# A change to a kernel

A Trainium2 kernel in raw Bass. Each change is traced through the code before it is run; then its result is given, and at the end why.

## The inputs

From the reference program:

~~~python
D_MODEL = 1024
BATCH = 1
SEQ = 512
DEPTH = 1
NSA_HEADS = 16
NSA_KV_GROUPS = 4
NSA_Q_PER_GROUP = NSA_HEADS // NSA_KV_GROUPS
NSA_HEAD_DIM = 64
CMP_BLOCK = 32
CMP_STRIDE = 16
CMP_HIDDEN = 4 * NSA_HEAD_DIM
SEL_BLOCK = 64
SEL_TOPK = 8
WINDOW = 512
Q_BLOCK = 64
SSM_D_INNER = 2 * D_MODEL
SSM_HEAD_DIM = 64
SSM_HEADS = SSM_D_INNER // SSM_HEAD_DIM
SSM_GROUPS = 4
SSM_STATE = 128
SSM_CONV = 4
SSM_CHUNK = 128
FFN_HIDDEN = 2816
FFN_CONV = 3
Q_W = NSA_HEADS * NSA_HEAD_DIM
KV_W = NSA_KV_GROUPS * NSA_HEAD_DIM
NSA_GATE_W = 3 * NSA_HEADS
SSM_BC_W = SSM_GROUPS * SSM_STATE
SSM_XBC_W = SSM_D_INNER + 2 * SSM_BC_W
IN_SIZES = (Q_W, KV_W, KV_W, KV_W, KV_W, KV_W, KV_W, NSA_GATE_W, SSM_D_INNER, SSM_XBC_W, SSM_HEADS, D_MODEL, D_MODEL)
IN_W = Q_W + 6 * KV_W + NSA_GATE_W + SSM_D_INNER + SSM_XBC_W + SSM_HEADS + 2 * D_MODEL
EPS = 1e-6
NEG_INF = -1e30
kernel_name = 'hybrid_nsa_ssd_convglu_block'
~~~

The reference program's inputs, by name, type and shape:

~~~text
x: float32 [1, 512, 1024]
norm1_w: float32 [1, 1024]
w_in: float32 [1, 1024, 9808]
nsa_q_gain: float32 [1, 64]
nsa_k_gain: float32 [1, 3, 64]
cmp_pe_k: float32 [1, 32, 64]
cmp_pe_v: float32 [1, 32, 64]
cmp_wk1: float32 [1, 2048, 256]
cmp_wk2: float32 [1, 256, 64]
cmp_wv1: float32 [1, 2048, 256]
cmp_wv2: float32 [1, 256, 64]
ssm_conv_w: float32 [1, 4, 3072]
ssm_conv_b: float32 [1, 3072]
ssm_dt_bias: float32 [1, 32]
ssm_a_log: float32 [1, 32]
ssm_d: float32 [1, 32]
ssm_norm_w: float32 [1, 2048]
w_proj_a: float32 [1, 1024, 1024]
w_proj_b: float32 [1, 2048, 1024]
w_out: float32 [1, 1024, 1024]
norm2_w: float32 [1, 1024]
ffn_w_up: float32 [1, 1024, 5632]
ffn_conv_w: float32 [1, 3, 5632]
ffn_conv_b: float32 [1, 5632]
ffn_w_down: float32 [1, 2816, 1024]
~~~

## The kernel

This version passes the check below. Parts that the changes do not touch are left out, as marked.

~~~python
from contextlib import ExitStack
import concourse.bass as bass
from concourse import mybir
F32 = mybir.dt.float32
F32R = mybir.dt.float32r
I32 = mybir.dt.int32
ALU = mybir.AluOpType
ACT = mybir.ActivationFunctionType
AX = mybir.AxisListType
ds = bass.ds
P = 128
T = 512
NT = T // P
D = 1024
KD = D // P
G = 4
R = 4
DH = 64
# ... lines 19 to 29 left out
C_Q, C_KC, C_VC, C_KS, C_VS, C_KW, C_VW = 0, 1024, 1280, 1536, 1792, 2048, 2304
# ... lines 31 to 37 left out
GROUP_BLOCKS = 14
GATE_BLOCKS = 2 * KD
EARLY_GATES = 8
U_GRP = B_GRP = PRE_BLOCKS
# ... lines 42 to 47 left out
OB, OC, OQ, OZ, OX = 0, 1, 2, 6, 10
# ... lines 49 to 53 left out
    before = [v for v in range(u) if slot_of(v) == slot_of(u)]
# ... lines 55 to 65 left out
def program(nc, io, out, spill):
    with ExitStack() as ctx:
# ... lines 68 to 123 left out
        cw1 = [sb(f"cw1_{i}", [P, 16, 256], c=pre) for i in range(2)]
        cw2 = [sb(f"cw2_{i}", [P, 2, DH], c=pre) for i in range(2)]
# ... lines 126 to 199 left out
        tb = [bank("t0"), bank("t1")]
# ... lines 201 to 205 left out
        p_loaded, c_loaded, cst_ready, pe_added = (sem(n) for n in ("p_loaded", "c_loaded", "cst_ready", "pe_added"))
# ... lines 207 to 219 left out
        s_fill, s_rel, c_sub, c_exp, pc_ready = (sem(n) for n in (
            "s_fill", "s_rel", "c_sub", "c_exp", "pc_ready"))
# ... lines 222 to 243 left out
        K_BACK, K_CS, K_Y, K_CMP, K_XZ, K_BT, K_ST, K_YO = 0, 4, 5, 17, 43, 47, 49, 52
        K_UNIT = [9, 13, 19, 23, 27, 31, 35, 39]
        def tau_of(g, k):
            if g == 0:
                return TP + k - (4 if k >= K_Y + 4 else 0)
            return TP + g * TG - 4 + (k - K_Y if g == G else k)
# ... lines 250 to 262 left out
        def x_unit(g, q):
            if q >= 4:
                return U_GRP + GROUP_BLOCKS * g + (OB, OC)[q - 4]
            return X0_UNITS[q] if g == 0 else U_GRP + GROUP_BLOCKS * (g - 1) + OX + q
        def wide(t):
            return t[:, :, :].rearrange("p (a b) n -> p a (b n)", a=2)
        def rows_of(slot):
            cw, fw = io["ssm_conv_w"][0], io["ffn_conv_w"][0]
            return [((CW, cw.rearrange("w (b p) -> (w b) p", p=P), 96),
                     (CB_, io["ssm_conv_b"].rearrange("l (b p) -> (l b) p", p=P), 24)),
                    ((FW01, fw[0:2].rearrange("w (b p) -> (w b) p", p=P), 88),
                     (PEK, io["cmp_pe_k"][0].rearrange("(k a) d -> k (a d)", a=2), 16),
                     (PEV, io["cmp_pe_v"][0].rearrange("(k a) d -> k (a d)", a=2), 16)),
                    ((N1, io["norm1_w"].rearrange("l (b p) -> (l b) p", p=P), 8),
                     (N2, io["norm2_w"].rearrange("l (b p) -> (l b) p", p=P), 8),
                     (SN, io["ssm_norm_w"].rearrange("l (b p) -> (l b) p", p=P), 16),
                     (FW2, fw[2:3].rearrange("w (b p) -> (w b) p", p=P), 44),
                     (FBI, io["ffn_conv_b"].rearrange("l (b p) -> (l b) p", p=P), 44))][slot]
# ... lines 281 to 291 left out
        def w_in_cols(c, n=P):
            return io["w_in"][0, :, c:c + n] if isinstance(c, int) else io["w_in"][0, :, ds(c, n)]
        @block.sync
        def _(sp):
            def load(u, parts):
                if u >= 2:
                    sp.wait_ge(w_lo, u - 1)
                for dst, src in parts:
                    sp.dma_start(dst, src).then_inc(w_loaded[u % 2], 16)
            def halves(u, w):
                v, dst = w.rearrange("(k p) n -> p k n", p=P), wraw[u % 2]
                load(u, [(dst[:, 0:4, :], v[:, 0:4, :]), (dst[:, 4:8, :], v[:, 4:8, :])])
# ... lines 304 to 307 left out
            x_v = io["x"][0].rearrange("(i p) d -> p i d", p=P)
            for i in range(NT):
                sp.dma_start(xt[:, i, :], x_v[:, i, :]).then_inc(x_loaded[i], 16)
            sides(0, w_in_cols(C_GATE, 48), 48, w_in_cols(C_DT, 80), 80)
            halves(1, w_in_cols(C_KC))
            sp.wait_ge(prow_zero, 1)
            for slot in range(2):
                for r0, src, n in rows_of(slot):
                    sp.dma_start(prow[r0:r0 + n, slot, :], src).then_inc(p_loaded, 16)
            for half in range(2):
                cols = slice(DH * half, DH * (half + 1))
                sp.dma_start(prow[QG:QG + 1, 0, cols], io["nsa_q_gain"]).then_inc(p_loaded, 16)
                sp.dma_start(prow[KG:KG + 3, 0, cols], io["nsa_k_gain"][0]).then_inc(p_loaded, 16)
            for q, name in enumerate(("ssm_dt_bias", "ssm_a_log")):
                sp.dma_start(drow[:, q, :], io[name].broadcast_to((P, SH))).then_inc(p_loaded, 16)
# ... lines 323 to 334 stand in the diff
                k, v = ((C_KS, C_VS), (C_KW, C_VW))[b - 2]
                sides(u, w_in_cols(g * DH + k, DH), DH, w_in_cols(g * DH + v, DH), DH)
            def x_in(u, g, q):
                halves(u, w_in_cols(g * 512 + (C_X + P * q)))
            def gate_unit(s):
# ... lines 340 to 345 stand in the diff
            for q in range(1, 4):
                x_in(9 + q, 0, q)
            for g in range(G):
                u0 = U_GRP + GROUP_BLOCKS * g
                halves(u0 + OB, w_in_cols(g * P + C_B))
                halves(u0 + OC, w_in_cols(g * P + C_C))
                for b in range(4):
                    if g < G - 1:
                        qkv(u0 + OQ + b, g + 1, b)
                    else:
                        halves(u0 + OQ + b, w_in_cols(b * P + C_GA))
                for b in range(4):
                    halves(u0 + OZ + b, w_in_cols(g * 512 + (C_Z + P * b)))
                for q in range(4):
                    if g < G - 1:
                        x_in(u0 + OX + q, g + 1, q)
                    else:
                        halves(u0 + OX + q, w_in_cols((4 + q) * P + C_GA))
            for s in range(EARLY_GATES, EARLY_GATES + 5):
                gate_unit(s)
            def y_rows(i):
                sp.dma_start(yT[1][:, 4 * i:4 * i + 4, :].bitcast(F32),
                             spill[4 * i:4 * i + 4].rearrange("k p t -> p k t")).then_inc(y_loaded[i], 16)
            sp.wait_ge(bar[0], 3)
            for i in range(2):
                sp.wait_ge(o_stored[i], 16 * (G + 1))
            sp.wait_ge(z_stored, 64 * (G + 1))
# ... lines 373 to 378 left out
            for m in range(KD):
                for q in range(3):
                    if m == 0 and q == 1:
                        y_rows(5)
                    w = (io["w_proj_a"], io["w_proj_b"], io["w_proj_b"])[q][0, D * (q // 2):D * (q // 2 + 1), :]
                    halves(m * 3 + (U_MRG + q), w[:, m * P:(m + 1) * P])
# ... lines 385 to 387 left out
            def out_unit(q):
                wide_load(U_OUT + q, io["w_out"][0], q % 4, q // 4)
# ... lines 390 to 392 left out
            sp.wait_ge(bar[1], 3)
            for i in range(NT):
                sp.dma_start(xres[:, i, :], x_v[:, i, :]).then_inc(xr_loaded, 16)
# ... lines 396 to 399 left out
            for j in range(FB):
                for q in range(2):
                    halves(j * 2 + (U_UP + q), io["ffn_w_up"][0, :, j * P + F * q:j * P + F * q + P])
            out_v = out[0].rearrange("(i p) d -> p i d", p=P)
            def store(n):
                h, i = n // NT, n % NT
                sp.wait_ge(o_ready, n + 1)
                sp.dma_start(out_v[:, i, D // 2 * h:D // 2 * (h + 1)], otile[i][:, :]).then_inc(out_done[i], 16)
            for q in range(FB):
                wide_load(U_DN + q, io["ffn_w_down"][0], q % (FB // 2), q // (FB // 2))
# ... lines 410 to 413 left out
            for i in range(NT):
                sp.wait_ge(out_done[i], 32)
        CONSTS = 7
        @block.gpsimd
        def _(pool):
# ... lines 419 to 447 left out
            pool.wait_ge(c_loaded, 80)
            for g in range(G):
# ... lines 450 to 465 left out
                if g < G - 1:
# ... lines 467 to 470 left out
                    pool.wait_ge(t_fill, tau_of(g, K_YO + 1) + 1)
# ... lines 472 to 474 left out
        def _(pe):
# ... lines 476 to 478 left out
            def transposes(tau, par, pieces):
# ... lines 480 to 484 left out
            def ktile(par, slot, kk, movs, k, last):
                hi, lo = movs[0][:, k, :], movs[1][:, k, :]
                w, wl = whi[slot][:, kk, :], wlo[slot][:, kk, :]
                nc.tensor.matmul(gb[par][:, :], w, hi, start=k == 0, stop=False)
                nc.tensor.matmul(gb[par][:, :], w, lo, start=False, stop=False)
                return nc.tensor.matmul(gb[par][:, :], wl, hi, start=False, stop=last)
            def gemm(B, par, units, movs, between=None, rows_ready=(0, 0)):
# ... lines 492 to 494 left out
                for q, (u, n) in enumerate(units):
# ... lines 496 to 498 left out
                    for kk in range(n):
                        if between and k in between:
                            between[k]()
                        ins = ktile(par, slot_of(u), kk, movs, k, k == total - 1)
                        k += 1
                    ins.then_inc(mm_done, 1)
            def backs(e, g):
                tau = tau_of(g, K_BACK + e)
                par = tau % 2
                pe.wait_ge(tokn_ready, g * 4 + (e + 1))
                transposes(tau, par, [(tb[par][:, P * i:P * (i + 1)], tokn[e][:, i, :]) for i in range(NT)])
            def half_pair(u, h, between=None):
# ... lines 511 to 514 left out
                for t in range(2):
                    cols = slice(P * (2 * h + t), P * (2 * h + t + 1))
                    out_ = gb[u % 2][:, 256 * t:256 * (t + 1)].rearrange("p (a n) -> p a n", a=2)
                    for k in range(KD):
                        if between and (8 * t + k) % 2 == 0 and (8 * t + k) // 2 in between:
                            between[(8 * t + k) // 2]()
# ... lines 521 to 525 left out
            def start():
                def columns(k, tiles):
# ... lines 528 to 531 left out
                    for i in tiles:
                        last = nc.tensor.transpose(xT_banks[k][:, P * i:P * (i + 1)], xt[:, i, P * k:P * (k + 1)],
                                                   ident[:, :])
                    if NT - 1 in tiles:
                        last.then_inc(xT_fill, 1)
                for tiles in ((0, 1), (2, 3)):
                    for i in tiles:
                        pe.wait_ge(xn_ready[i], 1)
                    for k in range(KD - 1):
                        columns(k, tiles)
# ... lines 542 to 553 left out
            def block_of(u, between=None):
                gemm(u, u % 2, [(u, 8)], hT, between)
            pe.wait_ge(const_ready, CONSTS)
            pe.wait_ge(n_loaded, 16 * 5)
            transposes(0, 0, [(tb[0][:, 0:P], prow[:, 2, :])])
            start()
            pe.wait_ge(g_rel, 1)
            transposes(1, 1, [(tb[1][:, P * i:P * (i + 1)], small[:, P * i:P * (i + 1)]) for i in range(NT)])
            for b in range(2, 5):
                block_of(b)
            half_pair(5, 0)
            half_pair(6, 1)
            pe.wait_ge(pe_added, 4)
            pe.wait_ge(c_loaded, 64)
            fill(2)
            for q in range(2):
                for k in range(16):
                    src = (cst, cst2)[k // 8][q]
                    ins = nc.tensor.matmul(tb[0][0:NW, 256 * q:256 * (q + 1)],
                                           src[:, :, :].rearrange("p g n -> p (g n)")[:, k:k + 8 * NW - 7:8],
                                           cw1[q][:, k, :], start=k == 0, stop=k == 15)
            ins.then_inc(t_fill, 1)
            block_of(7)
            def hid_back():
                pe.wait_ge(hid_ready, 1)
                fill(3)
# ... lines 580 to 584 left out
            def second():
                pe.wait_ge(t_rel, 4)
                fill(4)
                for q in range(2):
                    for gg in range(G):
                        for m in range(2):
                            o = (q * G + gg) * DH
                            ins = nc.tensor.matmul(tb[0][0:NC, o:o + DH], hid[:, 2 * q + m, 32 * gg:32 * gg + NC],
                                                   cw2[q][:, m, :], start=m == 0, stop=m == 1)
# ... lines 594 to 598 left out
            for q, w in enumerate((tri_le, gt, ones)):
                ins = nc.tensor.matmul(tb[1][:, P * q:P * (q + 1)].rearrange("p (i h) -> p i h", i=NT), w[:, :],
                                       adt[:, :, :], start=True, stop=True)
            ins.then_inc(t_fill, 1)
            block_of(10)
            block_of(11)
            pe.wait_ge(kc_ready, 1)
            fill(6)
            for gg in range(G):
# ... lines 608 to 614 stand in the diff
                    return tau, tau % 2
                u0 = U_GRP + GROUP_BLOCKS * g
                def comp_scores(tiles):
                    pe.wait_ge(gcopy_ready, g + 1)
                    pe.wait_ge(r_lo, g * 6 + 8)
                    tau, par = T_(K_CS)
                    if tiles[0]:
                        fill(tau)
                    for i in tiles:
                        for r in range(R):
                            o = (i % 2 * R + r) * 64
                            ins = nc.tensor.matmul((tb[par] if i >= 2 else ob)[:, o:o + 64], qs[r][:, P * i:P * (i + 1)],
                                                   kcg[:, :, :].rearrange("p a c -> p (a c)"), start=True, stop=True)
                    if tiles[0]:
# ... lines 629 to 631 left out
                def scores(n):
                    r, br = n // 2, n % 2
                    for q, (bk, tiles) in enumerate(((s0, (3,)), (s1, (2,)), (s2, (1, 0)))):
                        if n:
                            pe.wait_ge(s_rel, g * SG + (3 * (n - 1) + q + 1))
                        for i in tiles:
# ... lines 638 to 643 left out
                def weighted_values(n):
# ... lines 645 to 650 left out
                    for j in range(NT):
                        pe.wait_ge(t_rel, tau_of(g, K_UNIT[n] + j) + 1)
# ... lines 653 to 657 left out
                    if br:
                        pe.wait_ge(vcg_ready, g + 1)
                        pe.wait_ge(t_rel, tau_of(g, K_CMP + 1) + 1)
# ... lines 661 to 663 left out
                    ins.then_inc(pv_done, 1)
                def first_scores():
                    pe.wait_ge(r_lo, g * 6 + 5)
                    pe.wait_ge(pc_copied, 1)
                    scores(0)
                def y_transposes(gy, bs):
                    pe.wait_ge(yn_ready, gy * 4 + 4)
                    for b in bs:
                        tau = tau_of(gy + 1, K_Y + b)
# ... lines 673 to 679 stand in the diff
                    r, br = n // 2, n % 2
                    if 0 < n < 7:
                        scores(n + 1)
                    def comp_transposes():
                        pe.wait_ge(pc_ready, g + 1)
                        for q in range(2):
                            tau, par = T_(K_CMP + q)
                            transposes(tau, par, [(tb[par][:, P * i:P * (i + 1)],
                                                   cs[:, 2 * q + i, :, :].rearrange("p r c -> p (r c)"))
                                                  for i in range(2)])
                    def p_transposes(js):
                        pe.wait_ge(p_ready, g * 8 + (n + 1))
                        for j in js:
                            tau, par = T_(K_UNIT[n] + j)
                            transposes(tau, par, [(tb[par][:, P * (i - j):P * (i - j + 1)],
                                                   prob[n % 2][:, off[i] + P * j:off[i] + P * (j + 1)])
                                                  for i in range(j, NT)])
                    at = {0: (2, 5), 7: (5, 7)}.get(n, (3, 6))
# ... lines 698 to 703 stand in the diff
                    if u in PAIRS or u - 1 in PAIRS:
                        half_pair(u, n % 2, between)
                    else:
                        block_of(u, between)
                def xz_transposes(c):
                    pe.wait_ge(xc_ready, g * 2 + 1)
                    tau, par = T_(K_XZ + c)
                    transposes(tau, par, [(tb[par][:, P * b:P * (b + 1)], xcx[:, b, P * c:P * (c + 1)])
                                          for b in range(4)])
                block_of(u0 + OX, {2: lambda: weighted_values(7), 3: lambda: xz_transposes(0), 4: lambda: xz_transposes(1),
# ... lines 714 to 725 left out
                for q in range(2):
                    tau, par = T_(K_BT + q)
                    transposes(tau, par, [(tb[par][:, P * c:P * (c + 1)], xbc[:, 0, P * (2 * q + c):P * (2 * q + c + 1)])
# ... lines 729 to 733 left out
                def states(c):
                    tau, par = T_(K_ST + c)
                    pe.wait_ge(t_rel, tau_of(g, K_BT + 1) + 1)
                    pe.wait_ge(xdt_ready, g * 4 + (c + 2))
                    fill(tau)
                    nc.tensor.matmul(tb[par][:, :], Bt[:, c, :], xdt2[:, c, :], start=True, stop=True).then_inc(t_fill, 1)
                block_of(u0 + OX + 1, {1: lambda: seg(0), 2: lambda: states(0), 3: lambda: seg(1), 4: lambda: states(1),
                                       6: lambda: states(2)})
                def step(k):
                    c = k // 2
                    yb = (ob, s0)[c % 2]
                    if k == 0:
                        pe.wait_ge(o_fold, g * R + R)
                    if k == 2:
                        pe.wait_ge(s_rel, g * SG + SG)
                    if k >= 4 and k % 2 == 0:
                        pe.wait_ge(yz_ready, g * 4 + (c - 1))
                    pe.wait_ge(m_ready, g * 8 + (k + 1))
                    for h in range(4):
                        e = 4 * (k % 2) + h
                        ins = nc.tensor.matmul(yb[:, DH * e:DH * (e + 1)], Ldec[k % 2][:, h, :],
                                               xdt[:, c, DH * e:DH * (e + 1)], start=e == 0, stop=e == SE - 1)
                    ins.then_inc(ymm, 1)
                    if k < 6:
                        seg(k + 2)
                    if k % 2 == 1 and k < 7:
                        cc = c + 1
                        tau, par = T_(K_YO + c)
                        pe.wait_ge(state_ready, g * 3 + cc)
                        fill(tau)
# ... lines 764 to 775 stand in the diff
            pe.drain().then_inc(bar[0], 1)
            ya = [y[:, 0:8, :] for y in yT]
            yb_ = [y[:, 8:24, :] for y in yT]
            for b in range(2, GATE_BLOCKS - EARLY_GATES):
                block_of(U_GAT + b)
            for m2 in range(KD // 2):
                for j in range(2):
                    def U(q):
                        return m2 * 6 + (U_MRG + 3 * j + q), 8
# ... lines 785 to 850 left out
        def _(act):
# ... lines 852 to 887 left out
            nc.scalar.activation(spt[5][:, 0, :], drow[:, 1, :], ACT.Exp).then_inc(ea_log, 1)
# ... lines 889 to 904 left out
            def evac_x(g, q):
                u = x_unit(g, q)
                act.wait_ge(mm_done, u + 1)
                if g:
                    act.wait_ge(conv_done, 6 * g)
                nc.scalar.activation(raw_tile(q), gb[u % 2][:, :], ACT.Copy).then_inc(g_rel, 1)
                hi(u + 3)
# ... lines 912 to 938 left out
            nc.scalar.activation(spt[1][:, :, :], spt[1][:, :, :], ACT.Exp).then_inc(sp_exp, 1)
# ... lines 940 to 948 left out
            evac_x(0, 0)
# ... lines 950 to 957 left out
            nc.scalar.activation(dec[:, :, :, :].rearrange("p q i h -> p (q i h)"), tb[1][:, 0:384], ACT.Exp).then_inc(t_rel, 1)
            evac_x(0, 1)
            evac_x(0, 2)
# ... lines 961 to 984 left out
            def y_back_out(g):
                act.wait_ge(t_rel, tau_of(g + 1, K_Y))
                for b in range(4):
                    tau = tau_of(g + 1, K_Y + b)
# ... lines 989 to 999 left out
            for g in range(G):
                u0 = U_GRP + GROUP_BLOCKS * g
                def T_(k):
                    tau = tau_of(g, k)
                    return tau, tau % 2
# ... lines 1005 to 1008 left out
                def evac_z(n):
                    u, h, half = u0 + OQ + n, n % 2, n // 2 - 2
# ... lines 1011 to 1014 left out
                def evac_mid(n):
                    if n == 0:
                        act.wait_ge(v_lo, g * 2 + 2)
                    if n >= 4:
                        evac_z(n)
                    elif g < G - 1:
                        evac_tokens(u0 + OQ + n, n % 2, n >= 2)
                    else:
                        evac_gate(u0 + OQ + n, gate_tile(n))
                def evac_late(q):
                    if g < G - 1:
                        evac_x(g + 1, q)
# ... lines 1027 to 1035 stand in the diff
                                             scale=pcol[:, 0, gain:gain + 1]).then_inc(r_hi, 1)
                    else:
                        r = 0 if e == 0 else 2
# ... lines 1039 to 1046 stand in the diff
                if g == 0:
                    head_bias(0, 0)
                heads_high(2)
                heads_high(3)
                evac_x(g, 4)
                if g == 0:
                    value_high(0)
                    value_high(1)
                    comp_bias(0)
# ... lines 1056 to 1065 left out
                def exps(n, tiles=(3, 2, 1, 0)):
                    for i in tiles:
                        act.wait_ge(s_rel, g * SG + (3 * n + {3: 0, 2: 1, 1: 2, 0: 2}[i] + 1))
                        o, w = off[i], P * (i + 1)
                        nc.scalar.activation(prob[n % 2][:, o:o + w], sneg[n % 2][:, o:o + w], ACT.Exp, scale=-1.0,
# ... lines 1071 to 1074 left out
                        act.wait_ge(adt_split, 1)
                    if k >= 2:
                        act.wait_ge(seg_fill, g * 8 + (k - 1))
                    for h in range(4):
                        e = g * SE + 4 * (k % 2) + h
                        ins_ = nc.scalar.activation(amask_lo[k % 2][:, h, :], tri_le[:, :], ACT.Copy,
                                                    scale=adtr[:, 1, k // 2, e:e + 1].bitcast(F32))
                    ins_.then_inc(am_lo, 1)
                exps(0)
# ... lines 1084 to 1093 stand in the diff
                        nc.scalar.activation(xcx[:, :, :], xcx[:, :, :], ACT.Silu).then_inc(xc_ready, 1)
                    if n in (2, 4, 6):
                        out_half(n // 2 - 1)
                    if n == 5:
                        o_out(0)
                    if n % 2 == 0 and 0 < n < 6:
                        head_bias(g, n // 2 + 1)
                    for j in range(NT):
                        tau, par = T_(K_UNIT[n] + j)
                        w = P * (NT - j)
                        t_wait(tau)
                        if n > 0 and j == 0:
                            act.wait_ge(pv_done, g * 8 + n)
# ... lines 1107 to 1112 stand in the diff
                            t_wait(tau)
                            nc.scalar.activation(pcT[0][:, 256 * q:256 * (q + 1)], tb[par][:, 0:256], ACT.Copy).then_inc(pcT_hi, 1)
                    if n == 0:
                        exps(1)
                    elif n < 7:
                        exps(n + 1, (1, 0))
                    if n < 6:
                        first_tap(g, CONVS[n])
                    evac_mid(n)
                    if n == 2 and g < G - 1:
                        comp_bias(g + 1)
                act.wait_ge(g_rel, u0 + OX)
# ... lines 1125 to 1129 left out
                for c in range(NT):
                    tau, par = T_(K_XZ + c)
                    t_wait(tau)
                    if c == 2:
                        t_wait(tau_of(g, K_XZ + 3))
                    nc.scalar.activation(xd[c], tb[par][:, :], ACT.Copy).then_inc(t_rel, 1)
# ... lines 1136 to 1138 left out
                act.wait_ge(t_rel, tau_of(g, K_BT))
                for q in range(2):
                    tau, par = T_(K_BT + q)
                    t_wait(tau)
                    nc.scalar.activation(Bt[:, 2 * q:2 * q + 2, :].rearrange("p c n -> p (c n)"), tb[par][:, 0:256],
                                         ACT.Copy).then_inc(t_rel, 1)
                def seg_e(k):
# ... lines 1146 to 1148 left out
                    nc.scalar.activation(Ldec[k % 2][:, :, :].rearrange("p h n -> p (h n)"), (s1, s2)[k % 2][:, :],
                                         ACT.Exp).then_inc(seg_exp, 1)
# ... lines 1151 to 1153 left out
                for c in range(3):
                    if c == 1:
                        seg_e(1)
                    tau, par = T_(K_ST + c)
                    t_wait(tau)
                    dst = state[:, 0, :] if c == 0 else stc[:, c - 1, :]
                    nc.scalar.activation(dst, tb[par][:, :], ACT.Copy).then_inc(t_rel, 1)
                am_low(2)
                am_low(3)
                evac_late(1)
                for k in range(8):
                    if k < 6:
                        seg_e(k + 2)
                    if k < 4:
                        am_low(k + 4)
# ... lines 1169 to 1174 stand in the diff
                        evac_late(2)
            y_square(G - 1, 3)
            evac_late(3)
            y_scale(G - 1)
            act.wait_ge(z_stored, 64 * G)
            y_back_out(G - 1)
            for b in range(2):
                evac_gate(U_GAT + b, gate_tile(EARLY_GATES + b))
            act.drain().then_inc(bar[0], 1)
# ... lines 1184 to 1216 left out
            def x1_square(n):
                h, i = n // NT, n % NT
                act.wait_ge(x1_ready, n + 1)
                if n >= 2:
                    act.wait_ge(x1_sumsq, n - 1)
                nc.scalar.activation(u_c[n % 2][:, :], x1[:, i, D // 2 * h:D // 2 * (h + 1)], ACT.Square,
                                     accum_out=xss[:, h, i:i + 1]).then_inc(x1_sumsq, 1)
# ... lines 1224 to 1227 left out
            for q in range(KD):
                if q < KD - 1:
                    hi(U_OUT + q + 3)
                if q == 5:
                    x1_square(0)
                    x1_square(1)
                    h2_high(0)
                    h2_high(1)
                if q == 6:
                    x1_square(2)
# ... lines 1238 to 1248 stand in the diff
            def silu_gate(j):
                act.wait_ge(u_conv, j * 2 + 2)
                nc.scalar.activation(u_c[0][:, :], u_c[0][:, :], ACT.Silu).then_inc(silu_u, 1)
            def a_round(j):
                act.wait_ge(a_ready, j + 1)
                dst = aT[0][:, j, :] if isinstance(j, int) else aT[0][:, ds(j, 1), :].rearrange("p a t -> p (a t)")
                nc.scalar.activation(dst, u_a[:, :], ACT.Copy).then_inc(a_hi, 1)
            for j in range(1, FB):
                hi(j * 2 + (U_UP + 2))
# ... lines 1258 to 1265 left out
        def _(dve):
# ... lines 1267 to 1290 left out
            def lo(u):
                dve.wait_ge(w_hi, u + 1)
                V.tensor_tensor(wlo[slot_of(u)][:, :, :], wraw[u % 2][:, :, :], whi[slot_of(u)][:, :, :].bitcast(F32),
                                ALU.subtract).then_inc(w_lo, 1)
# ... lines 1295 to 1419 left out
            dve.wait_ge(c_loaded, 80)
# ... lines 1421 to 1438 left out
            def value_low(g, br):
                dve.wait_ge(v_hi, g * 2 + (br + 1))
                V.tensor_tensor(vst[:, br, :, 1, :], tokq[:, 2 + br, :, DH:P], vst[:, br, :, 0, :].bitcast(F32),
                                ALU.subtract).then_inc(v_lo, 1)
            for g in range(G):
                u0 = U_GRP + GROUP_BLOCKS * g
                def T_(k):
                    return tau_of(g, k)
                def rel(k):
# ... lines 1448 to 1456 stand in the diff
                                               t_[rows, :].bitcast(F32), ALU.mult, ALU.subtract).then_inc(r_lo, 1)
                    dve.wait_ge(r_lo, g * 6 + (4 if e == 0 else 8))
                    dve.sem_inc(t_rel, 1)
                def k_lo(e):
                    dve.wait_ge(r_hi, g * 6 + (e + 2))
                    gain = HEADS[e][1]
                    V.scalar_tensor_tensor(kll[e - 1][:, :], tb[T_(K_BACK + e) % 2][:, :], pcol[:, 0, gain:gain + 1],
# ... lines 1464 to 1470 stand in the diff
                q_lo(3, 2)
                def ttr(n):
                    r = n // 2
                    dve.wait_ge(hb_ready, g * R + r + 1)
                    for q, (bk, tiles) in enumerate(((s0, (3,)), (s1, (2,)), (s2, (1, 0)))):
                        dve.wait_ge(s_fill, g * SG + (3 * n + q + 1))
                        for i in tiles:
                            o, w = 256 if i == 0 else 0, P * (i + 1)
# ... lines 1479 to 1487 left out
                lo(u0 + 2)
# ... lines 1489 to 1491 left out
                for half in range(2):
                    if half:
                        dve.wait_ge(t_fill, T_(K_CS) + 1)
                    part = (ob, tb[T_(K_CS) % 2])[half][:, :].rearrange("p (n a c) -> p n a c", a=2, c=32)
                    rows = slice(8 * half, 8 * half + 8)
                    seq.done(V.tensor_tensor(cs3[:, rows, :], part[:, :, 0, 0:NC], cb3[:, rows, :], ALU.add))
                    seq.fence()
                    V.tensor_tensor(cs3[:, rows, :], part[:, :, 1, 0:NC], cs3[:, rows, :],
# ... lines 1500 to 1502 left out
                seq.done(V.tensor_reduce(cstat[:, 0, :], cs3, AX.X, ALU.max))
                seq.fence()
                V.tensor_tensor(cs3, cs3, cstat[:, 0, :].unsqueeze(2).broadcast_to((P, NT * R, NC)),
                                ALU.subtract).then_inc(c_sub, 1)
                lo(u0 + 3)
                def comp_probs():
                    dve.wait_ge(c_exp, g + 1)
                    seq.done(V.tensor_reduce(cstat[:, 0, :], cs3, AX.X, ALU.add))
# ... lines 1511 to 1520 left out
                    V.tensor_tensor(cs3, cs3, cstat[:, 0, :].unsqueeze(2).broadcast_to((P, NT * R, NC)),
                                    ALU.mult).then_inc(pc_ready, 1)
                def scale(n):
                    r, br = n // 2, n % 2
                    dve.wait_ge(p_exp, g * 32 + (4 * n + 4))
                    seq.done(V.reciprocal(pscale[n % 2][:, :], rsum[n % 2][:, :]))
                    seq.fence()
                    seq.done(V.tensor_tensor(pscale[n % 2][:, :], pscale[n % 2][:, :], gcols[:, :, r, 1 + br], ALU.mult))
                    seq.fence()
                    for i in range(NT):
                        pr = prob[n % 2][:, off[i]:off[i] + P * (i + 1)]
                        ins_ = V.tensor_scalar(pr, pr, pscale[n % 2][:, i:i + 1], None, ALU.mult)
# ... lines 1533 to 1542 stand in the diff
                                        pT[0][:, offT[j]:offT[j] + w].bitcast(F32), ALU.subtract).then_inc(t_rel, 1)
                def cmp_low():
                    for q in range(2):
                        dve.wait_ge(pcT_hi, g * 2 + (q + 1))
                        cols = slice(256 * q, 256 * (q + 1))
                        V.tensor_tensor(pcT[1][:, cols], tb[T_(K_CMP + q) % 2][:, 0:256], pcT[0][:, cols].bitcast(F32),
                                        ALU.subtract).then_inc(t_rel, 1)
                def out_fold(r):
                    dve.wait_ge(o_half, g * R + (r + 1))
                    half = slice(DH * (r % 2), DH * (r % 2) + DH)
                    V.tensor_tensor(obuf[r // 2][half, :], ob[half, :], obuf[r // 2][half, :], ALU.add).then_inc(o_fold, 1)
                def bc(ap, n=SE, w=DH):
                    return ap.unsqueeze(2).broadcast_to((P, n, w))
                def heads(ap):
                    return ap.rearrange("p (e d) -> p e d", e=SE)
                for n in range(8):
                    scale(n)
                    if n < 7:
# ... lines 1561 to 1566 stand in the diff
                    if n == 3 and g < G - 1:
                        dve.wait_ge(g_rel, u0 + OQ + 2)
                        q_sums()
# ... lines 1570 to 1576 stand in the diff
                    if n == 1:
                        cmp_low()
                    if 0 < n < 7:
                        conv(g, CONVS[n - 1])
                if g < G - 1:
                    seq.fence()
                    qk_root(g + 1)
                out_fold(3)
                for c in range(NT):
# ... lines 1586 to 1597 left out
                lo(u0 + 12)
                def combine(c):
                    dve.wait_ge(ymm, g * 8 + (2 * c + 2))
                    yb = (ob, s0)[c % 2]
                    if c == 0:
                        dve.wait_ge(z_ready, g + 1)
                        dve.wait_ge(xd_ready, g * 4 + 1)
                    seq.done(V.tensor_tensor(xd[c], yb[:, :], xd[c], ALU.add))
                    seq.fence()
                    V.tensor_tensor(zs[:, c, :], xd[c], zs[:, c, :], ALU.mult).then_inc(yz_ready, 1)
                def from_state(c):
                    dve.wait_ge(t_fill, T_(K_YO + c - 1) + 1)
                    if c > 1:
                        dve.wait_ge(yz_ready, g * 4 + c)
                    V.tensor_tensor(heads(yoff[:, :]), heads(tb[T_(K_YO + c - 1) % 2][:, :]),
                                    bc(dec[:, 0, c, ds(g * SE, SE)]), ALU.mult).then_inc(t_rel, 1)
                    rel(K_YO + c - 1)
# ... lines 1615 to 1625 stand in the diff
                            V.tensor_copy(rstd[:, 0:1], state[:, 0, 0:1]).then_inc(state_ready, 1)
                        else:
                            seq.done(V.tensor_tensor(heads(state[:, k, :]), heads(state[:, k - 1, :]),
                                                     bc(dec[:, 2, k, ds(g * SE, SE)]), ALU.mult))
                            seq.fence()
                            V.tensor_tensor(state[:, k, :], state[:, k, :], stc[:, k - 1, :], ALU.add).then_inc(state_ready, 1)
                            dve.wait_ge(state_ready, g * 3 + (k + 1))
                    if k == 3:
                        lo(u0 + 13)
# ... lines 1635 to 1642 stand in the diff
            lo(U_GAT + 2)
            lo(U_GAT + 3)
            dve.drain().then_inc(bar[0], 1)
            dve.wait_ge(bar[0], 3)
            dve.sem_inc(mrg_ready, 2)
            for s in range(EARLY_GATES + 2, GATE_BLOCKS):
                lo(U_GAT - EARLY_GATES + s + 2)
                if s > EARLY_GATES + 2:
                    i = s - EARLY_GATES - 3
# ... lines 1652 to 1764 left out
_INS = ['x', 'norm1_w', 'w_in', 'nsa_q_gain', 'nsa_k_gain', 'cmp_pe_k', 'cmp_pe_v', 'cmp_wk1', 'cmp_wk2', 'cmp_wv1',
        'cmp_wv2', 'ssm_conv_w', 'ssm_conv_b', 'ssm_dt_bias', 'ssm_a_log', 'ssm_d', 'ssm_norm_w', 'w_proj_a',
        'w_proj_b', 'w_out', 'norm2_w', 'ffn_w_up', 'ffn_conv_w', 'ffn_conv_b', 'ffn_w_down']
def kernel(**inputs):
# ... lines 1769 to 1772 left out
    arrays, io = {}, {}
    for name in _INS:
        a = np.ascontiguousarray(inputs[name])
        arrays[f"in_{name}"] = a
        io[name] = nc.dram_tensor(f"in_{name}", a.shape, mybir.dt.from_np(a.dtype), kind="ExternalInput").ap()
    out = nc.dram_tensor("out", (1, T, D), F32, kind="ExternalOutput").ap()
    spill = nc.dram_tensor("spill", (24, P, T), F32, kind="Internal").ap()
    program(nc, io, out, spill)
    r = run_bass_kernel_spmd(nc, [arrays], core_ids=[0])
    return r.results[0]["out"]
~~~

## The check

Each version is built for the chip and then run in the instruction-level simulator with its race detector on. The run must end, and the outputs must be finite and agree with the reference within bounds. A version can fail by a data race, a semaphore race, a deadlock, NaN or inf, wrong values, a read of memory that it has not written, or a refusal by the build. The simulator fills memory that was never written with NaN and refuses most reads of bytes that still belong to an earlier tile.

## Change 1, to the kernel above

~~~diff
--- before.py
+++ after.py
@@ -323,12 +323,11 @@
             sp.dma_start(drow[:, 2, :], io["ssm_d"].broadcast_to((P, SH))).then_inc(c_loaded, 16)
             halves(2, w_in_cols(C_KC + P))
             halves(3, w_in_cols(C_KC + 2 * P))
-            for q, name in enumerate(("cmp_wk1", "cmp_wv1")):
-                sp.dma_start(cw1[q][:, :, :], io[name][0].rearrange("(k p) n -> p k n", p=P)).then_inc(c_loaded, 16)
-            for q, name in enumerate(("cmp_wk2", "cmp_wv2")):
-                sp.dma_start(cw2[q][:, :, :], io[name][0].rearrange("(k p) n -> p k n", p=P)).then_inc(c_loaded, 16)
-            for b in range(4, 5):
-                halves(b, w_in_cols(C_KC + P * (b - 1)))
+            def compressor(tiles, names):
+                for tile, name in zip(tiles, names):
+                    sp.dma_start(tile[:, :, :], io[name][0].rearrange("(k p) n -> p k n", p=P)).then_inc(c_loaded, 16)
+            compressor(cw1[0:1], ("cmp_wk1",))
+            halves(4, w_in_cols(C_KC + 3 * P))
             def qkv(u, g, b):
                 if b < 2:
                     return halves(u, w_in_cols(g * 256 + (C_Q + P * b)))
@@ -340,6 +339,8 @@
                 halves(s + (U_GAT - EARLY_GATES), w_in_cols(s * P + C_GA))
             qkv(5, 0, 0)
             qkv(6, 0, 1)
+            compressor(cw1[1:2], ("cmp_wv1",))
+            compressor(cw2, ("cmp_wk2", "cmp_wv2"))
             x_in(7, 0, 0)
             qkv(8, 0, 2)
             qkv(9, 0, 3)
@@ -608,7 +609,7 @@
                 ins = nc.tensor.transpose(tb[0][:, 32 * gg:32 * gg + NC],
                                           kdup[:, gg, :, :].rearrange("p a d -> p (a d)"), ident[0:NC, 0:NC])
             ins.then_inc(t_fill, 1)
-            block_of(12, {6: lambda: backs(0, 0), 7: lambda: backs(1, 0)})
+            block_of(12, {2: lambda: backs(0, 0), 5: lambda: backs(1, 0)})
             for g in range(G):
                 def T_(k):
                     tau = tau_of(g, k)
@@ -673,7 +674,7 @@
                         transposes(tau, tau % 2, [(tb[tau % 2][:, P * c:P * (c + 1)], zs[:, c, P * b:P * (b + 1)])
                                                   for c in range(NT)])
                 block_of(u0 + OB, {1: lambda: backs(2, g), 3: lambda: backs(3, g), 6: first_scores})
-                late_y = {6: lambda: y_transposes(g - 1, (0, 1)), 7: lambda: y_transposes(g - 1, (2, 3))} if g else {}
+                late_y = {6: lambda: y_transposes(g - 1, (0, 1)), 7: lambda: y_transposes(g - 1, (2,))} if g else {}
                 block_of(u0 + OC, {1: lambda: comp_scores((0, 1)), 3: lambda: comp_scores((2, 3)), 5: lambda: scores(1),
                                    **late_y})
                 for n in range(8):
@@ -698,6 +699,8 @@
                     between = {at[0]: lambda: p_transposes((0, 1)), at[1]: lambda: p_transposes((2, 3))}
                     if n:
                         between[1] = lambda: weighted_values(n - 1)
+                    elif g:
+                        between[0] = lambda: y_transposes(g - 1, (3,))
                     if n == 1:
                         between[7] = comp_transposes
                     u = u0 + OQ + n
@@ -764,12 +767,9 @@
                         nc.tensor.matmul(tb[par][:, :], xbc[:, 1, P * cc:P * (cc + 1)], state[:, cc - 1, :],
                                          start=True, stop=True).then_inc(t_fill, 1)
                 block_of(u0 + OX + 2, {0: lambda: step(0), 2: lambda: step(1), 4: lambda: step(2), 6: lambda: step(3)})
-                def last_step():
-                    step(7)
-                    if g < G - 1:
-                        backs(0, g + 1)
-                ahead = {7: lambda: backs(1, g + 1)} if g < G - 1 else {}
-                block_of(u0 + OX + 3, {0: lambda: step(4), 2: lambda: step(5), 4: lambda: step(6), 6: last_step, **ahead})
+                ahead = {3: lambda: backs(0, g + 1), 7: lambda: backs(1, g + 1)} if g < G - 1 else {}
+                block_of(u0 + OX + 3, {0: lambda: step(4), 2: lambda: step(5), 4: lambda: step(6), 6: lambda: step(7),
+                                       **ahead})
             block_of(U_GAT, {7: lambda: y_transposes(G - 1, (0,))})
             block_of(U_GAT + 1, {0: lambda: y_transposes(G - 1, (1,)), 1: lambda: y_transposes(G - 1, (2,)),
                                  2: lambda: y_transposes(G - 1, (3,))})
@@ -1027,9 +1027,10 @@
                     else:
                         act.wait_ge(conv_done, G * 6)
                         evac_gate(u0 + OX + q, gate_tile(4 + q))
-                def heads_high(e):
+                def heads_high(e, g=g):
                     gain = HEADS[e][1]
-                    tau, par = T_(K_BACK + e)
+                    tau = tau_of(g, K_BACK + e)
+                    par = tau % 2
                     t_wait(tau)
                     if e in (1, 2):
                         nc.scalar.activation(khh[e - 1][:, :], tb[par][:, :], ACT.Copy,
@@ -1039,8 +1040,9 @@
                         for rows in (slice(0, DH), slice(DH, P)):
                             nc.scalar.activation(qs[r + rows.start // DH][rows, :], tb[par][rows, :], ACT.Copy,
                                                  scale=pcol[rows, 0, gain:gain + 1]).then_inc(r_hi, 1)
-                heads_high(0)
-                if g:
+                if g == 0:
+                    heads_high(0)
+                else:
                     y_square(g - 1, 3)
                 heads_high(1)
                 evac_x(g, 3)
@@ -1084,10 +1086,7 @@
                 if g:
                     y_scale(g - 1)
                     y_back_out(g - 1)
-                evac_x(g, 5)
-                act.wait_ge(c_sub, g + 1)
                 cs3 = cs[:, :, :, :].rearrange("p i r c -> p (i r) c")[:, :, 0:NC]
-                nc.scalar.activation(cs3, cs3, ACT.Exp).then_inc(c_exp, 1)
                 for n in range(8):
                     if n == 7:
                         act.wait_ge(conv_done, g * 6 + 6)
@@ -1107,6 +1106,10 @@
                         nc.scalar.activation(pT[0][:, offT[j]:offT[j] + w], tb[par][:, 0:w], ACT.Copy).then_inc(pT_hi, 1)
                         if 0 < n < 7 and j == 1:
                             exps(n + 1, (3, 2))
+                        if n == 0 and j == 1:
+                            evac_x(g, 5)
+                            act.wait_ge(c_sub, g + 1)
+                            nc.scalar.activation(cs3, cs3, ACT.Exp).then_inc(c_exp, 1)
                     if n == 1:
                         for q in range(2):
                             tau, par = T_(K_CMP + q)
@@ -1169,6 +1172,8 @@
                     if k < 2 and g < G - 1:
                         head_bias(g + 1, k)
                         value_high(k)
+                    if k == 7 and g < G - 1:
+                        heads_high(0, g + 1)
                     if k >= 3 and k % 2 == 1:
                         y_square(g, (k - 3) // 2)
                     if k == 5:
@@ -1238,11 +1243,11 @@
                     x1_square(3)
                     h2_high(2)
                     h2_high(3)
+            for n in range(NT, 2 * NT):
+                x1_square(n)
             for k in range(4, KD):
                 h2_high(k)
             hi(U_UP + 2)
-            for n in range(NT, 2 * NT):
-                x1_square(n)
             hi(U_UP + 3)
             act.wait_ge(rrow_fill, 1)
             nc.scalar.activation(rrow[:, :], tb[0][:, :], ACT.Copy).then_inc(rrow_ready, 1)
@@ -1448,9 +1453,9 @@
                     dve.wait_ge(t_rel, T_(k) + 1)
                 gcols = gates[:, :, ds(g * 12, 12)].rearrange("p i (r b) -> p i r b", b=3)
                 cs3 = cs[:, :, :, :].rearrange("p i r c -> p (i r) c")[:, :, 0:NC]
-                def q_lo(e, r):
+                def q_lo(e, r, g=g):
                     dve.wait_ge(r_hi, g * 6 + (2 if e == 0 else 6))
-                    bank_ = tb[T_(K_BACK + e) % 2]
+                    bank_ = tb[tau_of(g, K_BACK + e) % 2]
                     for rows, other in ((slice(0, DH), slice(DH, P)), (slice(DH, P), slice(0, DH))):
                         t_ = qs[r + rows.start // DH]
                         V.scalar_tensor_tensor(t_[other, :], bank_[rows, :], pcol[rows, 0, QG:QG + 1],
@@ -1464,7 +1469,8 @@
                                            khh[e - 1][:, :].bitcast(F32), ALU.mult, ALU.subtract).then_inc(r_lo, 1)
                     dve.wait_ge(r_lo, g * 6 + (e + 4))
                     dve.sem_inc(t_rel, 1)
-                q_lo(0, 0)
+                if g == 0:
+                    q_lo(0, 0)
                 k_lo(1)
                 lo(u0 + 1)
                 k_lo(2)
@@ -1533,10 +1539,10 @@
                         if i < NT - 1:
                             seq.done(ins_)
                     ins_.then_inc(p_ready, 1)
-                def p_low(n):
+                def p_low(n, js=range(NT)):
                     if n == 0 and g:
                         rel(K_UNIT[0] - 1)
-                    for j in range(NT):
+                    for j in js:
                         dve.wait_ge(pT_hi, g * 32 + (4 * n + j + 1))
                         w = P * (NT - j)
                         V.tensor_tensor(pT[1][:, offT[j]:offT[j] + w], tb[T_(K_UNIT[n] + j) % 2][:, 0:w],
@@ -1561,6 +1567,8 @@
                         ttr(n + 1)
                     if n in (2, 4, 6):
                         out_fold(n // 2 - 1)
+                    if n == 0:
+                        p_low(0, (0, 1))
                     lo(u0 + 4 + n)
                     if n == 2 and g < G - 1:
                         key_consts(g + 1)
@@ -1570,7 +1578,7 @@
                     if n == 5 and g < G - 1:
                         dve.wait_ge(g_rel, u0 + OQ + 4)
                         k_sums()
-                    p_low(n)
+                    p_low(n, range(NT) if n else (2, 3))
                     if n == 0:
                         comp_probs()
                         value_consts(g)
@@ -1615,11 +1623,13 @@
                     dve.wait_ge(xd_ready, g * 4 + (c + 1))
                     seq.done(V.tensor_tensor(xd[c], xd[c], yoff[:, :], ALU.add))
                     seq.fence()
-                for k in range(8):
+                def masked(k):
                     c = k // 2
                     dve.wait_ge(seg_exp, g * 8 + (k + 1))
                     V.tensor_tensor(Ldec[k % 2][:, :, :], Ldec[k % 2][:, :, :],
                                     CBm[:, c:c + 1, :].broadcast_to((P, 4, P)), ALU.mult).then_inc(m_ready, 1)
+                for k in range(6):
+                    masked(k)
                     if k < 3:
                         rel(K_ST + k)
                         if k == 0:
@@ -1635,8 +1645,13 @@
                     if k >= 3 and k % 2 == 1:
                         combine((k - 3) // 2)
                         from_state((k - 1) // 2)
-                    if k == 5:
-                        lo(u0 + 14)
+                masked(6)
+                masked(7)
+                combine(2)
+                from_state(3)
+                if g < G - 1:
+                    q_lo(0, 0, g + 1)
+                lo(u0 + 14)
                 combine(3)
             y_root(G - 1)
             lo(U_GAT + 1)
~~~

### Trace

1. Hunks in order.
 - SP: `cw1[1]` and both `cw2` loads (`c_loaded`) move behind `qkv(6, 0, 1)`.
 - PE: `backs(0, 0)` and `backs(1, 0)` move to keys 2 and 5 of block 12.
 - PE: the b=3 y transpose moves from block OC to key 0 of unit OQ.
 - PE: `backs(0, g + 1)` moves to key 3 of OX+3.
 - ACT: `heads_high` takes `g`, and e=0 of group g+1 runs at k == 7 (`qs`, `r_hi`).
 - ACT: `evac_x(g, 5)` and the compressed Exp move into n=0 after j=1 (`g_rel`, `c_exp`).
 - ACT: `x1_square(4..7)` moves ahead of `h2_high(4..)`.
 - DVE: `q_lo` takes `g` and runs early; `p_low(0)` is split; the eight-trip loop is partly unrolled, with `lo(u0 + 14)` later (`t_rel`, `r_lo`, `w_lo`).

2. SP counts. The `c_loaded` order is still ssm_d, cw1[0], cw1[1], cw2[0], cw2[1]: 16, 32, 48, 64, 80. The slices `cw1[0:1]`, `cw1[1:2]` and `cw2` pair with one, one and two names, so all four tiles are written once. PE's `c_loaded, 64` can in principle be met by four of five DMAs, since the Trainium skill's DMA page gives no FIFO completion. Set and order match the old ones; what changes is the spacing, and now two weight loads precede cw1[1]. The exposure is not enlarged, but it is not closed either.

3. Can the later loads hang? `qkv(6)` waits `w_lo` >= 5, so `lo(0..4)`. PE consumes blocks 2 to 4 and half pairs 5 and 6 before waiting for `c_loaded`. DVE's printed `c_loaded, 80` stands at the end of the preamble, and Pool's stands just before its group loop. The exact place of `lo(4)` is left out. No printed line makes it wait for the compressor.

4. Block 12. ACT does `heads_high(0)`, then `heads_high(1)`, then `evac_x(g, 3)` for unit 12. Both backs therefore already had to finish without `mm_done` 13, and any key inside block 12 serves. Tau order stays TP, TP+1. The tokn producer is left out.

5. Y transposes. For g=1 the relative taus are K_Y+0..3 = 5..8, and unit 0 takes 9..12. PE now issues 5, 6, 7 in OC, 8 at key 0 of OQ, 9 and 10 at key 2, and 11 and 12 at key 5. That is tau order. Key 0 is legal in both routines: `half_pair` maps (8t+k)//2 to 0 at t=k=0, and the gemm tests `k in between`.
   Can ACT starve PE? `y_back_out(g - 1)` now needs OQ begun. OQ is unit u0+2 and needs bank u0 freed: `evac_x(g, 4)` precedes on ACT. Its weights need `hi(u0+2)`, from `evac_x(g, 3)`, and `lo(u0 + 2)`, which DVE does before the compressed scores; where it runs as a half pair they also need `hi(u0+3)`, from `evac_x(g, 4)`, and `lo(u0 + 3)`, which DVE does right after `c_sub`. It begins. `zs` is rewritten only from n >= 4.

6. ACT n=0. It copies j=0 and j=1, then evacuates u0+1. The wait for tau 9 needs p_ready from `scale(0)`. Tau 10 needs tau 8 released, which `y_back_out` did. For g=0, j=1 is TP+6 and needs TP+4, the CS tau, which DVE releases before `c_sub`. So ACT reaches `evac_x(g, 5)`. PE is inside u0+2 and needs the bank of u0+1 only for u0+3. `g_rel` still rises in order: u0, u0+1, then `evac_mid(0)`.

7. DVE n=0. The sequence is `scale(0)`, `ttr(1)`, `p_low(0, (0, 1))`, then `lo(u0 + 4)`. The lo needs `hi(u0+4)`, issued by `evac_x(g, 5)` after ACT's j=1 copy. That copy waits on nothing DVE still owes. If `lo` had stayed ahead of the low halves, ACT would still have progressed, since p_ready comes from `scale(0)`. Then taus 11 and 12 need 9 and 10 released, and DVE has done so. `p_low(0, (2, 3))` waits `pT_hi` 3 and 4, which ACT issues after its Exp; the Exp waits `c_sub`, given earlier. `comp_probs` follows with `c_exp`.
   Is `t_rel` ordered across engines? `rel(K_UNIT[0] - 1)` stands in the first call, so ACT's tau 8 release precedes DVE's. In the second call it is already met. J indices 0,1 then 2,3 cover four once.

8. End of group on PE. `step(5)` at key 2 fills K_YO+2 = 54; key 3 fills the next group's tau 0; key 7 fills tau 1. With g=0: TP+50, then `tau_of(1, 0)` = TP+TG-4, adjacent if TG is 55 (its definition is left out, unchanged). `step(6)` and `step(7)` fill no tb tau. Backs 0 needs 53 released: `from_state(2)`, which DVE runs at k=5 needing `ymm` 4 and `step(3)`, all in OX+2. Backs 1 needs 54: `from_state(3)`, behind `masked(7)` (seg 7 is issued in `step(5)`) and `combine(2)` (`ymm` 6). Neither needs anything after key 3 of PE.

9. The DVE/ACT cycle. DVE's `q_lo(0, 0, g + 1)` waits `r_hi` (g+1)*6+2. ACT's `heads_high(0, g + 1)` stands at k == 7 before `y_square(g, 2)`; ahead of it is `evac_late(2)`, unit u0+12, already complete when PE is in OX+3. Its `hi(u0+15)` needs the load that waits `lo(u0+13)`, done at k=3. ACT reaches it, and DVE proceeds to `lo(u0 + 14)` and `combine(3)` with `ymm` 8 from `step(7)`. `y_square(g, 3)` comes afterwards on ACT. No cycle. Pool's wait on K_YO+1 is met by `step(3)`; its remaining lines are hidden.

10. Counters and banks. `r_lo` at g=1 starts at 8, and two more give 10 = 6+4, the wait before `sem_inc(t_rel, 1)`. `t_rel` for tau 0 follows `from_state(3)` on DVE itself. ACT and DVE both read the tau bank, but DVE waits until both ACT copies completed, so there is no PSUM collision. `from_state(3)` reads the other parity. `qs[0]` and `qs[1]` were last read by scores n <= 3 and the compressed scores, long before PE events on which ACT has waited. The g=0 first call is kept on both engines, and g=3 skips the early one on both.

11. The unrolled loop. `k < 3`, k == 3 and odd-k bodies cover 0..5; trips 6 and 7 had only masks, `combine(2)` and `from_state(3)`, and these follow. `lo(u0 + 14)` still precedes `lo(u0+15)` and its first PE use in the next OB. For g=3 it serves U_GAT, before `lo(U_GAT + 1)`.

12. `x1_square(4..7)` waits `x1_ready` 5..8 and its own earlier sums. The columns of half 1 should need all four x1 tiles of that half, so the squares should not need `h2_high(4)`. The producer lines are left out. Parity of `u_c` with the `n - 1` wait is unchanged.

13. Weighing: each printed wait has a supplier that does not depend on the waiter. The riskiest new access is ACT and DVE reading the next group's tau 0 bank at k == 7; the wait `r_hi, g * 6 + (2 if e == 0 else 6)` with the passed `g` closes it. Residual doubt is hidden tokn, Pool and x1 code. The forecast is that it passes.

Verdict before the run: it passes the check (chance of passing: 84 in 100).

### Result

The version failed with a semaphore race.

~~~text
SemaphoreRace: PE (I-1068) waits for semaphore $114 c_loaded >= 64, which can be met by SP (I-89) (incremented it to 48), SP (I-90) (incremented it to 64) and also by SP (I-90) (incremented it to 64), SP (I-91) (incremented it to 80): on hardware the wait may pass after either.
~~~

## Trying a fix

Step 2 found this, then wrongly dismissed it. SP I-89, I-90 and I-91 are cw1[1] (48), cw2[0] (64) and cw2[1] (80). PE I-1068's wait for 64 precedes reads of cw1[1], which may be the one missing. It needs all five: 80, as the DVE and Pool waits have.

~~~diff
--- before.py
+++ after.py
@@ -566,5 +566,5 @@
             half_pair(6, 1)
             pe.wait_ge(pe_added, 4)
-            pe.wait_ge(c_loaded, 64)
+            pe.wait_ge(c_loaded, 80)
             fill(2)
             for q in range(2):
~~~

Five loads give exactly 80, so no subset can meet the wait and no increment stays uncounted. SP issues the last three right after `qkv(6, 0, 1)`, whose load PE has already consumed, and their issue waits on nothing more from PE. No count changes, so a deadlock is unlikely. The remaining risk is a second fault in the moved y transposes, early heads or split `p_low` that this early message hid. Chance of passing: 85 in 100.

The patched version passed the check.

The run confirms that the wait for 80 cures the fault and that no moved hunk fails this check; the version was not run on a chip, and no run tested a hunk alone. The matmuls on `cw1` read no `cw2` tile, yet they now wait for both; the shared semaphore leaves no smaller safe threshold. The other printed `c_loaded` waits already use 80.

## Why change 1 failed

The deciding rule is on the Trainium skill's DMA page: a DMA's engines finish independently, so while two or more DMAs that share a semaphore are in flight, a partial sum of it does not say which transfer landed. Before the change, every `c_loaded` load was issued ahead of units 4, 5 and 6, whose blocks PE runs before this wait, so their completion likely covered the sum. On a chip the matmuls could read bytes of `cw1[1]` that its load had not yet written; this was not run.

The trace in hindsight. Step 2 saw that "PE's `c_loaded, 64` can in principle be met by four of five DMAs", then assumed "The exposure is not enlarged", and step 13 dropped the matter by saying that each wait has a supplier. A supplier rules out a hang; it does not rule out the wrong set of increments.

What was not asked is what had covered the threshold of 64. The printed PE order is `half_pair(5, 0)`, `half_pair(6, 1)`, then the wait. The DMA page says a semaphore increment lands only after every earlier write of that SDMA engine, and the `halves` loads span 128 partitions, hence 16 engines. Later units, once complete, therefore covered loads issued earlier. The waits by which PE learns that a unit's weights have landed are in left-out lines of `gemm` and `half_pair`, so this account of why the old threshold passed is inferred. Moving three loads behind unit 6 removes that cover; the patched version waits for the full sum instead.

Step 2 also miscounted: three units, 4, 5 and 6, now stand between `cw1[0]` and `cw1[1]`, each with two DMAs, not "two weight loads". Its count order and total of 80 were right.

To carry over. When DMA loads that share a semaphore are issued later, check each wait below their full sum: find what had made the partial threshold safe, here likely a later transfer of the same queue, already waited for and on every engine that they use, and whether that still holds.
